# A change to a kernel

A Trainium2 kernel in Tile. Each change is traced through the code before it is run; then its result is given, and at the end why.

## The inputs

From the reference program:

~~~python
D_MODEL = 1024
BATCH = 1
SEQ = 1024
DEPTH = 1
DEC_BATCH = 8
DEC_SEQ = 16
PAST_LEN = 1024
CHUNK = 64
N_PAST_CHUNKS = 8
BAND = (N_PAST_CHUNKS + 1) * CHUNK
HEAD_DIM = 64
ATT_W = D_MODEL // 2
N_HEADS = ATT_W // HEAD_DIM
CONV_CH = D_MODEL - ATT_W
N_CONV_GROUPS = CONV_CH // HEAD_DIM
MIX_W = ATT_W + CONV_CH
PROJ_W = 3 * ATT_W + 3 * CONV_CH
CONV_W = 3
REL_CLIP = 128
D_FF = ((8 * D_MODEL // 3 + 127) // 128) * 128
EPS = 1e-6
NEG_INF = -1e30
SCALE = HEAD_DIM ** -0.5
kernel_name = "hybrid_streaming_encoder_step"
_first_inputs = setup_inputs
_narrow_inputs = setup_inputs
~~~

The reference program's inputs, by name, type and shape:

~~~text
x_prompt: float32 [1, 1024, 1024]
x_sample: float32 [8, 16, 1024]
cache_attn_k: float32 [1, 8, 512, 8, 64]
cache_attn_v: float32 [1, 8, 512, 8, 64]
state_mix_conv: float32 [1, 8, 2, 512]
state_ffn_conv: float32 [1, 8, 2, 5632]
ln1: float32 [1, 1024]
w_in: float32 [1, 1024, 3072]
rel_table: float32 [1, 8, 257]
conv_w: float32 [1, 3, 512]
attn_g: float32 [1, 512]
conv_g: float32 [1, 512]
w_out: float32 [1, 1024, 1024]
ln2: float32 [1, 1024]
w_up: float32 [1, 1024, 5632]
fconv_w: float32 [1, 3, 5632]
fconv_b: float32 [1, 5632]
w_down: float32 [1, 2816, 1024]
final_norm: float32 [1024]
~~~

## The kernel

This version passes the check below. Lines that stand in the diff are not repeated here, as marked.

~~~python
# ... lines 1 to 3 stand in the diff
import concourse.tile as tile
from concourse import mybir
from concourse._compat import with_exitstack
F32 = mybir.dt.float32
R32 = mybir.dt.float32r
AF = mybir.ActivationFunctionType
ALU = mybir.AluOpType
P = 128
D = 1024
KT = 8
NB = 3
BT = 384
TOK = 1152
SEQ = 1024
NS = 8
TS = 16
NF = 22
PAIRS = 4
PAST = 512
NK = PAST + TS
EXT = 2 + SEQ + NS * (TS + 2)
# ... lines 25 to 31 stand in the diff
    smp = t[:, 2 + SEQ :].rearrange("p (s w) -> p s w", w=TS + 2)
    return [((0, 256), t[:, 2 + 768 : 2 + SEQ]), ((256, 384), smp[:, :, 2 : TS + 2])]
def conv_parts(t, b):
    if b < 2:
        return [((0, BT), t[:, b * BT : (b + 1) * BT])]
    smp = t[:, 2 + SEQ : 2 + SEQ + NS * (TS + 2)].rearrange("p (s w) -> p s w", w=TS + 2)
    return [((0, 256), t[:, 768:SEQ]), ((256, 384), smp[:, :, 0:TS])]
def like(ap, ref):
    if len(ref.shape) == 3:
        return ap.rearrange("p (s t) -> p s t", t=TS)
    return ap
@with_exitstack
def body(ctx: ExitStack, tc: tile.TileContext, A: dict):
    nc = tc.nc
    PSUM = bass.MemoryType.PSUM
# ... lines 47 to 53 stand in the diff
    cst = cp.tile([P, C_END], F32, name="cst")
    vecs = cp.tile([P, 36], F32, name="vecs")
    cw = cp.tile([P, 4, 3], F32, name="cw")
    chist = cp.tile([P, 4, NS, 2], F32, name="chist")
    cpst = cp.tile([P, 4, 2], F32, name="cpst")
    fw = cp.tile([P, 2 * NF, 4], F32, name="fw")
    RB = cp.tile([P, TOK], F32, name="RB")
# ... lines 61 to 67 stand in the diff
    smask = cst[:, C_SM : C_SM + 4]
    ln1, ln2, fing = vecs[:, 0:8], vecs[:, 8:16], vecs[:, 16:24]
    again, cgain = vecs[:, 24:28], vecs[:, 28:32]
    def bank(name):
        return pa.tile([P, 512], F32, tag="a", name=name)
    def load_w(src, wh=None, wl=None):
        wr = wp.tile([P, 1024], F32, tag="wr", name="wr")
        sync.dma_start(wr, src)
        if wh is None:
            wh = wp.tile([P, 1024], R32, tag="wh", name="wh")
            wl = wp.tile([P, 1024], R32, tag="wl", name="wl")
        act.activation(wh, wr, AF.Copy)
        vec.tensor_tensor(wl, wr, wh.bitcast(F32), ALU.subtract)
        return wh, wl
    def mm3(ps, lh, ll, rh, rl, start, stop):
        pe.matmul(ps, lh, rh, start=start, stop=False)
        pe.matmul(ps, lh, rl, start=False, stop=False)
        pe.matmul(ps, ll, rh, start=False, stop=stop)
    def unit(w, H, L, b, order=range(KT)):
        wh, wl = w
        ps = bank("pu")[:, :BT]
        for n, k in enumerate(order):
            ks = slice(k * P, (k + 1) * P)
            bs = slice(b * BT, (b + 1) * BT)
# ... lines 92 to 155 stand in the diff
                sq = small("gsq")
                act.activation(sq, src[:, b * BT : (b + 1) * BT], AF.Square)
                pe.matmul(st[32 * b : 32 * b + 32, :BT], ind, sq, start=True, stop=True)
            ve = small("gve")
# ... lines 160 to 167 stand in the diff
                ex = bank("pe")[:, :BT]
                rs = slice(32 * b, 32 * b + 32)
                pe.matmul(ex, selr[rs], yh[rs], start=True, stop=False)
# ... lines 171 to 223 stand in the diff
            sync.dma_start(bt, A["tab"][h])
            pool.memset(bt[0:64, 576:640], NEG)
            pool.memset(bt[64:128, 0:64], NEG)
            return bt
        def softmax(S, bias, n, halves):
            SC = p2.tile([P, 640], F32, tag="P", name="SC", bufs=5)
            nm = p2.tile([P, 1], F32, tag="nm", name="nm", bufs=4)
            l = p2.tile([P, 1], F32, tag="l", name="l", bufs=4)
            if halves:
                m = n // 2
                src = S.rearrange("p (a c) -> p a c", a=2)[:, :, :m]
                dst = SC[:, :n].rearrange("p (a c) -> p a c", a=2)
                bias = bias.rearrange("p (a c) -> p a c", a=2)
            else:
                src, dst = S[:, :n], SC[:, :n]
            vec.tensor_tensor_reduce(
                out=dst, in0=src, in1=bias, scale=-1.0, scalar=3e38, op0=ALU.add, op1=ALU.min, accum_out=nm
            )
# ... lines 242 to 252 stand in the diff
                ks = slice(kt0 * P + off, kt0 * P + off + w)
                pe.matmul(S[:, dst : dst + w], q, KH[:, ks], start=True, stop=False)
# ... lines 255 to 281 stand in the diff
                for s in range(2):
                    sync.dma_start(kc[:, s, :PAST], A["kc"][g, 4 * j + 2 * q + s])
                    t0 = (4 * j + 2 * q + s) * TS
                    pool.tensor_copy(kc[:, s, PAST:], NKt[:, g, t0 : t0 + TS])
                vc = p2.tile([P, 2, 4, P], F32, tag="k4", name="VC", bufs=6)
                for s in range(2):
                    sync.dma_start(vc[:, s], A["vc"][g, 4 * j + 2 * q + s])
                KC.append(kc)
                VC.append(vc)
            qb = QB[j]
            for hd in range(2):
                rs = slice(64 * hd, 64 * hd + 64)
                pool.tensor_copy(
# ... lines 295 to 301 stand in the diff
                        S[32 * s : 32 * s + 32, 512 * hf : 512 * hf + 264],
                        qb[:, s],
                        KC[s // 2][:, s % 2, 264 * hf : 264 * hf + 264],
                        start=True,
# ... lines 306 to 319 stand in the diff
                for s in range(4):
                    pe.matmul(
                        O[32 * s : 32 * s + 32, :P],
                        PT[:, c * P + 32 * s : c * P + 32 * s + 32],
                        VC[s // 2][:, s % 2, c],
                        start=c == 0,
                        stop=False,
                    )
            pe.matmul(O[:, :P], PT[:, 512:640], VS[:, g * P : (g + 1) * P], start=False, stop=True)
            om = p2.tile([P, P], F32, tag="om", name="om")
            vec.scalar_tensor_tensor(om, O[:, :P], l, hmask, ALU.mult, ALU.mult)
# ... lines 331 to 336 stand in the diff
            for b in range(NB):
# ... lines 338 to 343 stand in the diff
            smp = ext[:, 2 + SEQ :].rearrange("p (s w) -> p s w", w=TS + 2)
            pool.tensor_copy(smp[:, :, 0:2], chist[:, j])
            for b in range(NB):
                ps = unit(wu, xh, xl, b)
                bs = slice(b * BT, (b + 1) * BT)
                hu = small("hu")
# ... lines 350 to 355 stand in the diff
            act.activation(cv[:, :CV], ext[:, 0:CV], AF.Copy, scale=cw[:, j, 0:1])
# ... lines 357 to 385 stand in the diff
                for hd in range(2):
# ... lines 387 to 399 stand in the diff
    def bank(name):
        flip[0] ^= 1
        return (pa if flip[0] else pb).tile([P, 512], F32, tag="a", name=name)
# ... lines 403 to 418 stand in the diff
        return ML[k // 4][:, k % 4]
    def h2h(k):
        return H2H[k // 4][:, k % 4]
    def h2l(k):
        return H2L[k // 4][:, k % 4]
    sqa = big3("sqa")
    for c in range(KT):
        w = load_w(A["wout"][c])
        x2 = big3("x2")
        sync.dma_start(x2[:, :TOK].rearrange("p (b t) -> p b t", b=NB), A["x"][:, :, c].rearrange("b p t -> p b t"))
        for b in range(NB):
            ps = unit(w, mh, ml, b)
            bs = slice(b * BT, (b + 1) * BT)
            vec.tensor_tensor(x2[:, bs], ps, x2[:, bs], ALU.add)
        pool.dma_start(x2d[c], x2[:, :TOK])
        act.activation(h2h(c), x2[:, :TOK], AF.Copy, scale=ln2[:, c : c + 1])
        vec.scalar_tensor_tensor(
            h2l(c), x2[:, :TOK], ln2[:, c : c + 1], h2h(c).bitcast(F32), ALU.mult, ALU.subtract
        )
        if c == 0:
            act.activation(sqa[:, :TOK], x2[:, :TOK], AF.Square)
        else:
# ... lines 441 to 461 stand in the diff
    fhist = p3.tile([P, 2 * NF, NS, 2], F32, tag="fhist", name="fhist")
    fpst = p3.tile([P, 2 * NF, 2], F32, tag="fpst", name="fpst")
    sync.dma_start(fhist, A["fhist"])
    U0, U1 = (hp.tile([P, 4 * TOK], R32, tag="H", name=f"U{i}") for i in range(2))
    AHL = [u.rearrange("p (a t) -> p a t", a=2) for u in (U0[:, : 2 * TOK], U0[:, 2 * TOK :], U1[:, : 2 * TOK])]
    W1 = p3.tile([P, 2048], R32, name="W1")
    WD = [(u[:, o : o + 1024], u[:, o + 1024 : o + 2048]) for u, o in ((U1, 2 * TOK), (W1, 0))]
    def up_tile(n):
        w = load_w(A["wup"][n])
        ext = big3("fe")
        pool.memset(ext[:, 0:2], 0.0)
        smp = ext[:, 2 + SEQ :].rearrange("p (s w) -> p s w", w=TS + 2)
        pool.tensor_copy(smp[:, :, 0:2], fhist[:, n])
        for b in range(NB):
            ps = unit(w, h2h, h2l, b)
            for (lo, hi), dst in ext_parts(ext, b):
                vec.tensor_tensor(dst, like(ps[:, lo:hi], dst), like(RB[:, b * BT + lo : b * BT + hi], dst), ALU.mult)
        pool.tensor_copy(fpst[:, n], ext[:, SEQ : SEQ + 2])
        pool.tensor_copy(fhist[:, n], smp[:, :, TS : TS + 2])
        cv = big3("fc")
        act.activation(cv[:, :CV], ext[:, 0:CV], AF.Identity, scale=fw[:, n, 0:1], bias=fw[:, n, 3:4])
        for i in (1, 2):
            vec.scalar_tensor_tensor(cv[:, :CV], ext[:, i : i + CV], fw[:, n, i : i + 1], cv[:, :CV], ALU.mult, ALU.add)
        return cv
    def act_tile(f, dst):
        ga = up_tile(f)
        act.activation(ga[:, :CV], ga[:, :CV], AF.Silu)
        va = up_tile(NF + f)
        m = va
        vec.tensor_tensor(m[:, :SEQ], ga[:, :SEQ], va[:, :SEQ], ALU.mult)
        gs, vs = (
            t[:, 2 + SEQ : 2 + SEQ + NS * (TS + 2)].rearrange("p (s w) -> p s w", w=TS + 2)[:, :, 0:TS] for t in (ga, va)
        )
        ms = ga[:, 0:P]
        vec.tensor_tensor(ms.rearrange("p (s t) -> p s t", t=TS), gs, vs, ALU.mult)
        for src, o, n in ((m, 0, SEQ), (ms, SEQ, P)):
            act.activation(dst[:, 0, o : o + n], src[:, :n], AF.Copy)
            vec.tensor_tensor(dst[:, 1, o : o + n], src[:, :n], dst[:, 0, o : o + n].bitcast(F32), ALU.subtract)
    def down(fs, dst, wd, border=False):
        units = [(c, b) for c in range(KT) for b in range(NB)]
        if border:
            units = [(c, b) for b in range(NB) for c in range(KT)]
        for c, b in units:
            ps = bank("pd")[:, :BT]
            bs = slice(b * BT, (b + 1) * BT)
            for n, (a, w) in enumerate(zip(dst, wd)):
                cs = slice(c * P, (c + 1) * P)
                mm3(ps, w[0][:, cs], w[1][:, cs], a[:, 0, bs], a[:, 1, bs], n == 0, n == len(dst) - 1)
            av = ACC[c // 4][:, c % 4, bs]
            vec.tensor_tensor(av, ps, av, ALU.add)
    prev = None
    for ch in range(NF // 2):
        fs = (2 * ch, 2 * ch + 1)
        dst = [AHL[f % 3] for f in fs]
        for n, f in enumerate(fs):
            act_tile(f, dst[n])
            if n == 0 and prev is not None:
# ... lines 519 to 546 stand in the diff
    i = {k: np.asarray(v) for k, v in inputs.items()}
    f32 = np.float32
    xs = np.concatenate([i["x_prompt"][0], i["x_sample"].reshape(NS * TS, D)], axis=0)
    cols = np.concatenate([np.arange(0, 1024), np.arange(1536, 3072)])
    def col_tiles(w):
        return w.reshape(KT, P, -1, P).transpose(2, 1, 0, 3).reshape(-1, P, KT * P)
# ... lines 553 to 559 stand in the diff
        cst[32 * b, C_SEL : C_SEL + 64] = 1.0
        cst[32 * b + 16, C_SEL + 64 : C_SEL + P] = 1.0
    cst[:, C_HM : C_HM + P] = (r[:, None] // 16 % 2) == (r[None, :] // 64)
    cst[:, C_ST : C_ST + 64] = (r[:, None] // 32 * 16 + r[:, None] % 16) == np.arange(64)[None, :]
    cst[:, C_SM : C_SM + 4] = (r[:, None] // 32) == np.arange(4)[None, :]
    def feat(v):
        return v.reshape(-1, P).T
    vecs = np.concatenate(
        [feat(i["ln1"]), feat(i["ln2"]), feat(i["final_norm"]), feat(i["attn_g"]), feat(i["conv_g"]), np.zeros((P, 4), f32)],
        axis=1,
    )
    tab = i["rel_table"][0]
    tab = tab[:, np.minimum(P + PAST + r[:, None] - np.arange(640)[None, :], 2 * P)]
    wv = i["w_in"][0][:, 1024:1536].reshape(2, 4, P, 2, 256).transpose(3, 0, 2, 1, 4).reshape(2, 2, P, 1024)
    kc = i["cache_attn_k"][0].reshape(NS, PAST, PAIRS, P).transpose(2, 0, 3, 1)
    vc = i["cache_attn_v"][0].reshape(NS, 4, P, PAIRS, P).transpose(3, 0, 2, 1, 4)
    ins = {
        "x": xs.reshape(NB, BT, KT, P).transpose(0, 3, 2, 1),
        "win": col_tiles(i["w_in"][0][:, cols]),
        "wv": wv,
        "wout": col_tiles(i["w_out"][0]),
        "wup": col_tiles(i["w_up"][0]),
        "wdn": i["w_down"][0].reshape(NF, P, D),
        "kc": kc,
        "vc": vc,
        "chist": i["state_mix_conv"][0].reshape(NS, 2, 4, P).transpose(3, 2, 0, 1),
        "fhist": i["state_ffn_conv"][0].reshape(NS, 2, 2 * NF, P).transpose(3, 2, 0, 1),
        "vecs": vecs,
        "cw": i["conv_w"][0].reshape(3, 4, P).transpose(2, 1, 0),
        "fw": np.concatenate([i["fconv_w"][0], i["fconv_b"]], axis=0).reshape(4, 2 * NF, P).transpose(2, 1, 0),
        "tab": tab,
        "cst": cst,
    }
    outs = {
        "y": (NB, P, KT, BT),
        "kout": (PAIRS, P, 640),
        "vout": (P, 5, 512),
        "cpout": (P, 4, 2),
        "csout": (P, 4, NS, 2),
        "fpout": (P, 2 * NF, 2),
        "fsout": (P, 2 * NF, NS, 2),
    }
    ins = {k: np.ascontiguousarray(v) for k, v in ins.items()}
    nc = bacc.Bacc("TRN2", target_bir_lowering=False, num_devices=1)
    A = {}
    for k, v in ins.items():
        A[k] = nc.dram_tensor("in_" + k, v.shape, mybir.dt.from_np(v.dtype), kind="ExternalInput").ap()
    for k, s in outs.items():
        A[k] = nc.dram_tensor("out_" + k, s, F32, kind="ExternalOutput").ap()
    with tile.TileContext(nc) as tc:
        body(tc, A)
    res = run_bass_kernel_spmd(nc, [{"in_" + k: v for k, v in ins.items()}], core_ids=[0]).results[0]
    o = {k: np.asarray(res["out_" + k]) for k in outs}
    y = o["y"].transpose(0, 3, 2, 1).reshape(TOK, D)
    kk = o["kout"].transpose(2, 0, 1).reshape(640, 8, 64)
    vv = o["vout"].transpose(1, 0, 2).reshape(640, 8, 64)
    cs = o["csout"].transpose(2, 3, 1, 0).reshape(NS, 2, 512)
    fs = o["fsout"].transpose(2, 3, 1, 0).reshape(NS, 2, 2 * NF * P)
    c = np.ascontiguousarray
    return (
        c(y[:SEQ][None]),
        c(y[SEQ:].reshape(NS, TS, D)),
        c(kk[None, None, :512]),
        c(vv[None, None, :512]),
        c(o["cpout"].transpose(2, 1, 0).reshape(1, 1, 2, 512)),
        c(o["fpout"].transpose(2, 1, 0).reshape(1, 1, 2, 2 * NF * P)),
        c(kk[512:].reshape(1, NS, TS, 8, 64)),
        c(vv[512:].reshape(1, NS, TS, 8, 64)),
        c(cs[None]),
        c(fs[None]),
    )
~~~

## The check

Each version is built for the chip and then run in the instruction-level simulator with its race detector on. The run must end, and the outputs must be finite and agree with the reference within bounds. A version can fail by a data race, a semaphore race, a deadlock, NaN or inf, wrong values, a read of memory that it has not written, or a refusal by the build. The simulator fills memory that was never written with NaN and refuses most reads of bytes that still belong to an earlier tile. Tile gives a tile its slot at its first write; tiles of one tag take their slots in the order in which the code first writes them, while other ready work may be reordered; a deadlock over slots is found when the kernel is built.

## Change 1, to the kernel above

~~~diff
--- before.py
+++ after.py
@@ -1,3 +1,4 @@
+from collections import deque
 from contextlib import ExitStack
 import numpy as np
 import concourse.bass as bass
@@ -25,7 +26,7 @@
 CV = EXT - 2
 EPS = 1e-6
 NEG = -1e30
-C_ID, C_ONE, C_IND, C_SEL, C_HM, C_ST, C_SM, C_END = 0, 128, 256, 288, 416, 544, 608, 612
+C_ID, C_ONE, C_IND, C_SEL, C_HM, C_ST, C_SM, C_SC, C_END = 0, 128, 129, 161, 289, 417, 481, 485, 486
 def ext_parts(t, b):
     if b < 2:
         return [((0, BT), t[:, 2 + b * BT : 2 + (b + 1) * BT])]
@@ -47,7 +48,7 @@
     act, vec, pool, pe, sync = nc.scalar, nc.vector, nc.gpsimd, nc.tensor, nc.sync
     cp = ctx.enter_context(tc.tile_pool(name="cp", bufs=1))
     wp = ctx.enter_context(tc.tile_pool(name="wp", bufs=2))
-    hp = ctx.enter_context(tc.tile_pool(name="hp", bufs=6))
+    hp = ctx.enter_context(tc.tile_pool(name="hp", bufs=5))
     pa = ctx.enter_context(tc.tile_pool(name="pa", bufs=4, space=PSUM))
     dp = ctx.enter_context(tc.tile_pool(name="dp", bufs=1, space=bass.MemoryType.DRAM))
     x2d = [dp.tile([P, TOK], F32, name=f"x2d{c}", tag=f"x2d{c}") for c in range(KT)]
@@ -61,7 +62,9 @@
     RT = cp.tile([P, 9], F32, name="RT")
     selr = cp.tile([P, P], R32, name="selr")
     ident = cst[:, C_ID : C_ID + P]
-    ones = cst[:, C_ONE : C_ONE + P]
+    selc = cst[:, C_SC : C_SC + 1]
+    allone = cp.tile([P, P], F32, name="allone")
+    pool.memset(allone, 1.0)
     ind = cst[:, C_IND : C_IND + 32]
     hmask = cst[:, C_HM : C_HM + P]
     selt = cst[:, C_ST : C_ST + 64]
@@ -92,64 +95,72 @@
             mm3(ps, wh[:, ks], wl[:, ks], H(k)[:, bs], L(k)[:, bs], n == 0, n == KT - 1)
         return ps
     def rsqrt(tp, ve, out, npart=P, tag="h", width=BT, bufs=4):
-        r = tp.tile([P, width], F32, tag=tag, name="rsr", bufs=bufs)[:npart]
-        t = tp.tile([P, width], F32, tag=tag, name="rst", bufs=bufs)[:npart]
+        r = tp.tile([P, width], F32, tag=tag, name="rsr", bufs=bufs)[:npart, : ve.shape[1]]
+        t = tp.tile([P, width], F32, tag=tag, name="rst", bufs=bufs)[:npart, : ve.shape[1]]
         act.activation(r, ve, AF.Sqrt)
         vec.reciprocal(r, r)
         vec.tensor_tensor(t, r, r, ALU.mult)
         vec.scalar_tensor_tensor(t, t, -0.5, ve, ALU.mult, ALU.mult)
         vec.scalar_tensor_tensor(out, t, 1.5, r, ALU.add, ALU.mult)
-    def token_rstd(tp, s1, out, tag="h"):
-        ps = bank("pr")[:, :BT]
-        pe.matmul(ps, ones, s1, start=True, stop=True)
-        ve = tp.tile([P, BT], F32, tag=tag, name="rve", bufs=4)
-        vec.tensor_scalar(ve, ps, EPS, None, ALU.add)
-        rsqrt(tp, ve, out, tag=tag)
-    def sum8(sq):
-        vec.tensor_tensor(sq[:, 0:4], sq[:, 0:4], sq[:, 4:8], ALU.add)
-        vec.tensor_tensor(sq[:, 0:2], sq[:, 0:2], sq[:, 2:4], ALU.add)
-        vec.tensor_tensor(sq[:, 0], sq[:, 0], sq[:, 1], ALU.add)
-        return sq[:, 0]
+    def rstd_of(tp, rows, weight, rt, bank):
+        n = len(rows)
+        ps = bank("rs")
+        for t, row in enumerate(rows):
+            pe.matmul(ps[:, t : t + 1], row, weight, start=True, stop=True)
+        ve = tp.tile([P, 9], F32, tag="rv", name="ve", bufs=4)[:, :n]
+        vec.tensor_scalar(ve, ps[:, :n], EPS, None, ALU.add)
+        rsqrt(tp, ve, rt, tag="rv", width=9, bufs=4)
+        for lo in range(0, n, 3):
+            ps = bank("rb")
+            for t in range(lo, lo + 3):
+                d = tp.tile([P, P], F32, tag="rd", name="rd", bufs=2)
+                vec.tensor_scalar(d, allone, rt[:, t : t + 1], None, ALU.mult)
+                pe.matmul(ps[:, (t - lo) * P : (t - lo + 1) * P], d, ident, start=True, stop=True)
+            yield lo // 3, ps[:, :BT]
+    def block_rstd(tp, part, sq, rt, bank):
+        st = bank("st")
+        for k in range(KT):
+            c = slice(32 * (k % 4), 32 * (k % 4) + 32)
+            pe.matmul(st[c, :BT], allone[:, :32], sq(k), start=k < 4, stop=k >= 4)
+        act.activation(part, st[:, :BT], AF.Copy)
+        rows = [part[:, t * P : (t + 1) * P] for t in range(3)]
+        ((_, ps),) = rstd_of(tp, rows, selc, rt, bank)
+        return ps
     XH = [hp.tile([P, 4, TOK], R32, tag="H", name=f"XH{i}") for i in range(2)]
     XL = [hp.tile([P, 4, TOK], R32, tag="H", name=f"XL{i}") for i in range(2)]
     def xh(k):
         return XH[k // 4][:, k % 4]
     def xl(k):
         return XL[k // 4][:, k % 4]
-    with tc.tile_pool(name="p1", bufs=2) as p1:
-        for b in range(NB):
-            xr = p1.tile([P, KT, BT], F32, tag="xr", name="xr")
-            for q in range(2):
-                sync.dma_start(xr[:, 4 * q : 4 * q + 4], A["x"][b, :, 4 * q : 4 * q + 4])
-                if b == 0 and q == 0:
-                    pool.dma_start(vecs, A["vecs"])
-                    pool.dma_start(cst, A["cst"])
-            bs = slice(b * BT, (b + 1) * BT)
-            for k in range(KT):
-                act.activation(xh(k)[:, bs], xr[:, k], AF.Copy, scale=ln1[:, k : k + 1])
-                vec.scalar_tensor_tensor(
-                    xl(k)[:, bs], xr[:, k], ln1[:, k : k + 1], xh(k)[:, bs].bitcast(F32), ALU.mult, ALU.subtract
-                )
-            sq = p1.tile([P, KT, BT], F32, tag="sq", name="sq", bufs=1)
-            act.activation(sq, xr, AF.Square)
-            token_rstd(p1, sum8(sq), RB[:, bs])
-        pool.dma_start(cw, A["cw"])
-        pool.dma_start(chist, A["chist"])
-        pool.dma_start(fw, A["fw"])
-        ps = bank("prt")
-        for tt in range(9):
-            pe.matmul(ps[:, tt : tt + 1], RB[:, tt * P : (tt + 1) * P], ident[:, 0:1], start=True, stop=True)
-        vec.tensor_copy(RT, ps[:, :9])
-        vec.tensor_copy(selr, cst[:, C_SEL : C_SEL + P])
-    VF = hp.tile([P, 9, 512], F32, tag="H", name="VF")
     AR = hp.tile([P, 4, TOK], F32, tag="H", name="AR")
     with ExitStack() as s2:
         p2 = s2.enter_context(tc.tile_pool(name="p2", bufs=1))
-        pst = s2.enter_context(tc.tile_pool(name="pst", bufs=2, space=PSUM))
+        pst = s2.enter_context(tc.tile_pool(name="pst", bufs=1, space=PSUM))
         def big(dt=F32, name="t"):
             return p2.tile([P, EXT], dt, tag="t", name=name, bufs=3)
-        def small(name):
-            return p2.tile([P, BT], F32, tag="h", name=name, bufs=4)
+        def small(name, dt=F32):
+            return p2.tile([P, BT], dt, tag="h", name=name, bufs=4)
+        def half(name):
+            return p2.tile([P, 9 * 256], F32, tag="V2", name=name, bufs=2)
+        def load_x(b, late=()):
+            xr = [p2.tile([P, 2, BT], F32, tag="k4", name="xr", bufs=6) for _ in range(4)]
+            for q in range(4):
+                sync.dma_start(xr[q], A["x"][b, :, 2 * q : 2 * q + 2])
+                for f in late[q : q + 1]:
+                    f()
+            return xr
+        def split_x(b, xr):
+            bs = slice(b * BT, (b + 1) * BT)
+            for k in range(KT):
+                v = xr[k // 2][:, k % 2]
+                act.activation(xh(k)[:, bs], v, AF.Copy, scale=ln1[:, k : k + 1])
+                vec.scalar_tensor_tensor(
+                    xl(k)[:, bs], v, ln1[:, k : k + 1], xh(k)[:, bs].bitcast(F32), ALU.mult, ALU.subtract
+                )
+            for q in range(4):
+                act.activation(xr[q], xr[q], AF.Square)
+            ps = block_rstd(p2, small("rp"), lambda k: xr[k // 2][:, k % 2], RT[:, 3 * b : 3 * b + 3], bank)
+            vec.tensor_copy(RB[:, bs], ps)
         def group_norm(src, gain):
             st = bank("pg")
             for b in range(NB):
@@ -160,8 +171,7 @@
             vec.tensor_scalar(ve[:96], st[:96, :BT], EPS, None, ALU.add)
             y = small("gy")
             rsqrt(p2, ve[:96], y[:96], 96)
-            yh = p2.tile([P, BT], R32, tag="h", name="yh", bufs=4)
-            yl = p2.tile([P, BT], R32, tag="h", name="yl", bufs=4)
+            yh, yl = small("yh", R32), small("yl", R32)
             act.activation(yh[:96], y[:96], AF.Copy)
             vec.tensor_tensor(yl[:96], y[:96], yh[:96].bitcast(F32), ALU.subtract)
             for b in range(NB):
@@ -171,53 +181,69 @@
                 pe.matmul(ex, selr[rs], yl[rs], start=False, stop=True)
                 v = src[:, b * BT : (b + 1) * BT]
                 vec.scalar_tensor_tensor(v, v, gain, ex, ALU.mult, ALU.mult)
+        VH = {}
+        def v_tile(hf, w, tt):
+            ps = bank("pv")[:, :256]
+            for k in range(KT):
+                wh, wl = w[k // 4]
+                ks = slice((k % 4) * 256, (k % 4 + 1) * 256)
+                xs = slice(tt * P, (tt + 1) * P)
+                pe.matmul(ps, xh(k)[:, xs], wh[:, ks], start=k == 0, stop=False)
+                pe.matmul(ps, xl(k)[:, xs], wh[:, ks], start=False, stop=False)
+                pe.matmul(ps, xh(k)[:, xs], wl[:, ks], start=False, stop=k == KT - 1)
+            act.activation(VH[hf][:, tt * 256 : (tt + 1) * 256], ps, AF.Copy, scale=RT[:, tt : tt + 1])
+        def v_done(hf):
+            v = VH[hf].rearrange("p (t c) -> p t c", t=9)
+            pool.dma_start(A["vout"][:, :, hf * 256 : (hf + 1) * 256], v[:, 4:9])
+            pool.tensor_copy(VS[:, hf * 256 : (hf + 1) * 256], v[:, 8])
         def v_half(hf):
             w = [load_w(A["wv"][hf, q]) for q in range(2)]
+            VH[hf] = half(f"VH{hf}")
             for tt in range(9):
-                ps = bank("pv")[:, :256]
-                for k in range(KT):
-                    wh, wl = w[k // 4]
-                    ks = slice((k % 4) * 256, (k % 4 + 1) * 256)
-                    xs = slice(tt * P, (tt + 1) * P)
-                    pe.matmul(ps, xh(k)[:, xs], wh[:, ks], start=k == 0, stop=False)
-                    pe.matmul(ps, xl(k)[:, xs], wh[:, ks], start=False, stop=False)
-                    pe.matmul(ps, xh(k)[:, xs], wl[:, ks], start=False, stop=k == KT - 1)
-                act.activation(VF[:, tt, hf * 256 : (hf + 1) * 256], ps, AF.Copy, scale=RT[:, tt : tt + 1])
+                v_tile(hf, w, tt)
+                yield
+            v_done(hf)
         NQ = p2.tile([P, PAIRS, P], F32, name="NQ")
         NKt = p2.tile([P, PAIRS, P], F32, name="NKt")
         VS = p2.tile([P, 512], F32, name="VS")
         QB = [p2.tile([P, 4, 32], F32, name=f"QB{j}") for j in range(2)]
         NP = [p2.tile([P, NS, TS], F32, name=f"NP{j}") for j in range(2)]
-        for j in range(2):
-            pool.memset(QB[j], 0.0)
-            pool.memset(NP[j], 0.0)
+        QK = {}
+        def q_block(w, QF, b):
+            ps = unit(w, xh, xl, b)
+            bs = slice(b * BT, (b + 1) * BT)
+            vec.scalar_tensor_tensor(QF[:, bs], ps, 0.125, RB[:, bs], ALU.mult, ALU.mult)
+        def k_block(w, KF, b):
+            ps = unit(w, xh, xl, b)
+            bs = slice(b * BT, (b + 1) * BT)
+            vec.tensor_tensor(KF[:, bs], ps, RB[:, bs], ALU.mult)
+        def qk_done(g, QF, KF):
+            pool.dma_start(A["kout"][g], KF[:, 512:TOK])
+            pool.tensor_copy(NQ[:, g], QF[:, SEQ:TOK])
+            pool.tensor_copy(NKt[:, g], KF[:, SEQ:TOK])
+            QK[g] = QF, KF
         def project_qk(g):
             wq = load_w(A["win"][g])
             QF = big(name="QF")
             for b in range(NB):
-                ps = unit(wq, xh, xl, b)
-                bs = slice(b * BT, (b + 1) * BT)
-                vec.scalar_tensor_tensor(QF[:, bs], ps, 0.125, RB[:, bs], ALU.mult, ALU.mult)
+                q_block(wq, QF, b)
+                yield
             wk = load_w(A["win"][4 + g])
             KF = big(name="KF")
             for b in range(NB):
-                ps = unit(wk, xh, xl, b)
-                bs = slice(b * BT, (b + 1) * BT)
-                vec.tensor_tensor(KF[:, bs], ps, RB[:, bs], ALU.mult)
-            pool.dma_start(A["kout"][g], KF[:, 512:TOK])
-            pool.tensor_copy(NQ[:, g], QF[:, SEQ:TOK])
-            pool.tensor_copy(NKt[:, g], KF[:, SEQ:TOK])
-            return QF, KF
+                k_block(wk, KF, b)
+                yield
+            qk_done(g, QF, KF)
         def stacks(QF, KF, hd):
             own = slice(64 * hd, 64 * hd + 64)
             oth = slice(64 - 64 * hd, 128 - 64 * hd)
             QS, KH, KL = (p2.tile([P, SEQ], R32, tag="k4", name=n, bufs=6) for n in ("QS", "KH", "KL"))
+            act.activation(KH[own], KF[own, :SEQ], AF.Copy)
+            sync.dma_start(KH[oth].bitcast(F32), KH[own].bitcast(F32))
+            vec.tensor_tensor(KL[own], KF[own, :SEQ], KH[own].bitcast(F32), ALU.subtract)
+            sync.dma_start(KL[oth].bitcast(F32), KL[own].bitcast(F32))
             act.activation(QS[own], QF[own, :SEQ], AF.Copy)
             vec.tensor_tensor(QS[oth], QF[own, :SEQ], QS[own].bitcast(F32), ALU.subtract)
-            act.activation(KH[own], KF[own, :SEQ], AF.Copy)
-            vec.tensor_tensor(KL[own], KF[own, :SEQ], KH[own].bitcast(F32), ALU.subtract)
-            sync.dma_start(KH[oth].bitcast(F32), KH[own].bitcast(F32))
-            sync.dma_start(KL[oth].bitcast(F32), KL[own].bitcast(F32))
             return QS, KH, KL
         def load_bias(h):
             bt = p2.tile([P, 640], F32, tag="P", name="bt", bufs=5)
@@ -242,11 +268,11 @@
             act.activation(SC[:, :n], SC[:, :n], AF.Exp, bias=nm, scale=-1.0, accum_out=l)
             vec.reciprocal(l, l)
             return SC, l
-        def prompt_tile(g, hd, i, st, bt):
+        def prompt_front(i, st, bt):
             QS, KH, KL = st
             kt0 = max(0, i - 4)
             n = (i - kt0 + 1) * P
-            S = pst.tile([P, 1024], F32, tag="st", name="S")
+            S = pst.tile([P, 1024], F32, tag="S", name="S")
             q = QS[:, i * P : (i + 1) * P]
             parts = [(0, 0, n)] if n <= 512 else [(0, 0, 320), (512, 320, 320)]
             for dst, off, w in parts:
@@ -255,27 +281,27 @@
                 pe.matmul(S[:, dst : dst + w], q, KL[:, ks], start=False, stop=True)
             SC, l = softmax(S, bt[:, 640 - n : 640], n, n > 512)
             pool.tensor_scalar(SC[:, :n], SC[:, :n], l, 0.0, ALU.mult, ALU.add)
-            T = pst.tile([P, 1024], F32, tag="st", name="T")
-            for c in range(n // P):
+            return SC, kt0, n // P
+        def prompt_back(SC, n):
+            T = pst.tile([P, 1024], F32, tag="T", name="T")
+            for c in range(n):
                 pe.transpose(T[:, c * P : (c + 1) * P], SC[:, c * P : (c + 1) * P], ident)
-            act.activation(SC[:, :n], T[:, :n], AF.Copy)
-            return SC, kt0, n // P
-        def prompt_head_pair(g, i, st, bts):
-            pt = [prompt_tile(g, hd, i, st[hd], bts[hd]) for hd in range(2)]
+            act.activation(SC[:, : n * P], T[:, : n * P], AF.Copy)
+        def prompt_pv(g, i, pt):
             O = bank("po")
             kt0, n = pt[0][1:]
             for c in range(n):
                 for hd in range(2):
-                    col = (2 * g + hd) * 64
+                    col = (kt0 + c) * 256 + (2 * (g % 2) + hd) * 64
                     pe.matmul(
                         O[64 * hd : 64 * hd + 64, :P],
-                        VF[:, kt0 + c, col : col + 64],
+                        VH[g // 2][:, col : col + 64],
                         pt[hd][0][:, c * P : (c + 1) * P],
                         start=c == 0,
                         stop=c == n - 1,
                     )
             vec.tensor_copy(AR[:, g, i * P : (i + 1) * P], O[:, :P])
-        def sample_unit(g, j):
+        def sample_front(g, j, SB):
             KC, VC = [], []
             for q in range(2):
                 kc = p2.tile([P, 2, NK], F32, tag="k4", name="KC", bufs=6)
@@ -295,7 +321,7 @@
                     qb[rs, :, 16 * hd : 16 * hd + 16],
                     NQ[rs, g, j * 64 : j * 64 + 64].rearrange("p (s t) -> p s t", t=TS),
                 )
-            S = pst.tile([P, 1024], F32, tag="st", name="S")
+            S = pst.tile([P, 1024], F32, tag="S", name="S")
             for hf in range(2):
                 for s in range(4):
                     pe.matmul(
@@ -306,14 +332,15 @@
                         stop=True,
                     )
             SC, l = softmax(S, SB[:, :NK], NK, True)
-            np_ = NP[j]
             for s in range(4):
-                pool.tensor_scalar(np_[:, 4 * j + s], SC[:, PAST:NK], smask[:, s : s + 1], 0.0, ALU.mult, ALU.add)
-            T = pst.tile([P, 1024], F32, tag="st", name="T")
+                pool.tensor_scalar(NP[j][:, 4 * j + s], SC[:, PAST:NK], smask[:, s : s + 1], 0.0, ALU.mult, ALU.add)
+            return SC, l, VC
+        def sample_back(g, j, SC, l, VC):
+            T = pst.tile([P, 1024], F32, tag="T", name="T")
             for c in range(4):
                 pe.transpose(T[:, c * P : (c + 1) * P], SC[:, c * P : (c + 1) * P], ident)
-            pe.transpose(T[:, 512:640], np_.rearrange("p s t -> p (s t)"), ident)
-            PT = p2.tile([P, 640], F32, tag="P", name="PT", bufs=5)
+            pe.transpose(T[:, 512:640], NP[j].rearrange("p s t -> p (s t)"), ident)
+            PT = SC
             act.activation(PT, T[:, :640], AF.Copy)
             O = bank("pso")
             for c in range(4):
@@ -331,6 +358,7 @@
             O2 = bank("pso2")
             pe.matmul(O2[:, :64], om, selt, start=True, stop=True)
             act.activation(AR[:, g, SEQ + 64 * j : SEQ + 64 * j + 64], O2[:, :64], AF.Copy)
+        ZH = {}
         def mixer(j):
             wc = load_w(A["win"][12 + j])
             cf = big(name="cf")
@@ -338,6 +366,7 @@
                 ps = unit(wc, xh, xl, b)
                 bs = slice(b * BT, (b + 1) * BT)
                 vec.tensor_tensor(cf[:, bs], ps, RB[:, bs], ALU.mult)
+                yield
             wu = load_w(A["win"][16 + j])
             ext = big(name="ext")
             pool.memset(ext[:, 0:2], 0.0)
@@ -350,6 +379,7 @@
                 vec.tensor_tensor(hu, ps, RB[:, bs], ALU.mult)
                 for (lo, hi), dst in ext_parts(ext, b):
                     vec.tensor_tensor(dst, like(hu[:, lo:hi], dst), like(cf[:, b * BT + lo : b * BT + hi], dst), ALU.mult)
+                yield
             pool.tensor_copy(cpst[:, j], ext[:, SEQ : SEQ + 2])
             pool.tensor_copy(chist[:, j], smp[:, :, TS : TS + 2])
             cv = big(name="cv")
@@ -357,29 +387,89 @@
             for i in (1, 2):
                 vec.scalar_tensor_tensor(cv[:, :CV], ext[:, i : i + CV], cw[:, j, i : i + 1], cv[:, :CV], ALU.mult, ALU.add)
             wb = load_w(A["win"][8 + j])
+            if j % 2 == 0:
+                ZH[j // 2] = half(f"ZH{j // 2}")
+            z = ZH[j // 2][:, (j % 2) * TOK : (j % 2 + 1) * TOK]
             for b in range(NB):
                 ps = unit(wb, xh, xl, b)
                 bs = slice(b * BT, (b + 1) * BT)
                 zb = small("zb")
                 vec.tensor_tensor(zb, ps, RB[:, bs], ALU.mult)
                 for (lo, hi), c in conv_parts(cv, b):
-                    vec.tensor_tensor(like(ZR[:, j, b * BT + lo : b * BT + hi], c), like(zb[:, lo:hi], c), c, ALU.mult)
-            group_norm(ZR[:, j], cgain[:, j : j + 1])
-        def prompt_attention(g, QF, KF):
+                    vec.tensor_tensor(like(z[:, b * BT + lo : b * BT + hi], c), like(zb[:, lo:hi], c), c, ALU.mult)
+                yield
+            group_norm(z, cgain[:, j : j + 1])
+        fillers = deque()
+        def fill(n):
+            while n > 0 and fillers:
+                try:
+                    next(fillers[0])
+                    n -= 1
+                except StopIteration:
+                    fillers.popleft()
+        def drain():
+            while fillers:
+                fill(1)
+        def prompt_attention(g, rate):
             bts = [load_bias(2 * g + hd) for hd in range(2)]
-            st = [stacks(QF, KF, hd) for hd in range(2)]
+            st = [stacks(*QK[g], hd) for hd in range(2)]
+            todo, prev, owed = [], None, 0.0
             for i in range(8):
-                prompt_head_pair(g, i, st, bts)
-        qk = project_qk(0)
-        v_half(0)
-        prompt_attention(0, *qk)
-        v_half(1)
-        pool.tensor_copy(VS, VF[:, 8])
-        pool.dma_start(A["vout"], VF[:, 4:9])
-        for g in range(1, PAIRS):
-            qk = project_qk(g)
-            prompt_attention(g, *qk)
-        ZR = hp.tile([P, 4, TOK], F32, tag="H", name="ZR")
+                for hd in range(2):
+                    cur = (i, hd, prompt_front(i, st[hd], bts[hd]))
+                    owed += rate
+                    fill(int(owed))
+                    owed -= int(owed)
+                    if prev is not None:
+                        back(g, prev, todo)
+                    prev = cur
+            fill(1)
+            back(g, prev, todo)
+        def back(g, item, todo):
+            i, hd, (SC, kt0, n) = item
+            prompt_back(SC, n)
+            todo.append((SC, kt0, n))
+            if hd == 1:
+                prompt_pv(g, i, todo)
+                todo.clear()
+        def consts():
+            pool.dma_start(vecs, A["vecs"])
+            pool.dma_start(cst, A["cst"])
+        xr = load_x(0, [consts])
+        wq, wk = load_w(A["win"][0]), load_w(A["win"][4])
+        split_x(0, xr)
+        for j in range(2):
+            pool.memset(QB[j], 0.0)
+            pool.memset(NP[j], 0.0)
+        QF, KF = big(name="QF"), big(name="KF")
+        q_block(wq, QF, 0)
+        k_block(wk, KF, 0)
+        split_x(1, load_x(1))
+        q_block(wq, QF, 1)
+        k_block(wk, KF, 1)
+        split_x(2, load_x(2))
+        vec.tensor_copy(selr, cst[:, C_SEL : C_SEL + P])
+        pool.dma_start(cw, A["cw"])
+        pool.dma_start(chist, A["chist"])
+        pool.dma_start(fw, A["fw"])
+        q_block(wq, QF, 2)
+        k_block(wk, KF, 2)
+        qk_done(0, QF, KF)
+        for _ in v_half(0):
+            pass
+        fillers.extend([v_half(1), project_qk(1)])
+        prompt_attention(0, 15 / 16)
+        drain()
+        fillers.append(project_qk(2))
+        prompt_attention(1, 6 / 16)
+        drain()
+        fillers.extend([mixer(0), project_qk(3)])
+        prompt_attention(2, 15 / 16)
+        drain()
+        fillers.append(mixer(1))
+        prompt_attention(3, 9 / 16)
+        fillers.extend([mixer(2), mixer(3)])
+        prev = None
         for g in range(PAIRS):
             SB = p2.tile([P, 640], F32, tag="P", name="SB", bufs=5)
             for s in range(4):
@@ -387,13 +477,21 @@
                     r0 = 32 * s + 16 * hd
                     sync.dma_start(SB[r0 : r0 + 16, :NK], A["tab"][2 * g + hd, 0:TS, :NK])
             for j in range(2):
-                sample_unit(g, j)
-            group_norm(AR[:, g], again[:, g : g + 1])
-            mixer(g)
+                cur = (g, j, *sample_front(g, j, SB))
+                fill(2)
+                if prev is not None:
+                    sample_back(*prev)
+                    if prev[1] == 1:
+                        group_norm(AR[:, prev[0]], again[:, prev[0] : prev[0] + 1])
+                prev = cur
+        fill(1)
+        sample_back(*prev)
+        group_norm(AR[:, 3], again[:, 3:4])
+        drain()
         pool.dma_start(A["cpout"], cpst)
         pool.dma_start(A["csout"], chist)
     ctx2 = ctx.enter_context(ExitStack())
-    hq = ctx2.enter_context(tc.tile_pool(name="hq", bufs=2))
+    hq = ctx2.enter_context(tc.tile_pool(name="hq", bufs=3))
     p3 = ctx2.enter_context(tc.tile_pool(name="p3", bufs=1))
     pb = ctx2.enter_context(tc.tile_pool(name="pb", bufs=4, space=PSUM))
     flip = [0]
@@ -403,16 +501,17 @@
     def big3(name):
         return p3.tile([P, EXT], F32, tag="t", name=name, bufs=4)
     MH, ML = [], []
-    for src in (AR, ZR):
+    zr = [ZH[j // 2][:, (j % 2) * TOK : (j % 2 + 1) * TOK] for j in range(4)]
+    for src in ([AR[:, k] for k in range(4)], zr):
         h_ = hp.tile([P, 4, TOK], R32, tag="H", name="MH")
         l_ = hp.tile([P, 4, TOK], R32, tag="H", name="ML")
         for k in range(4):
-            act.activation(h_[:, k], src[:, k], AF.Copy)
-            vec.tensor_tensor(l_[:, k], src[:, k], h_[:, k].bitcast(F32), ALU.subtract)
+            act.activation(h_[:, k], src[k], AF.Copy)
+            vec.tensor_tensor(l_[:, k], src[k], h_[:, k].bitcast(F32), ALU.subtract)
         MH.append(h_)
         ML.append(l_)
     H2H = [hq.tile([P, 4, TOK], R32, tag="H", name="H2Ha"), hp.tile([P, 4, TOK], R32, tag="H", name="H2Hb")]
-    H2L = [hq.tile([P, 4, TOK], R32, tag="H", name="H2La"), hp.tile([P, 4, TOK], R32, tag="H", name="H2Lb")]
+    H2L = [hq.tile([P, 4, TOK], R32, tag="H", name="H2La"), hq.tile([P, 4, TOK], R32, tag="H", name="H2Lb")]
     def mh(k):
         return MH[k // 4][:, k % 4]
     def ml(k):
@@ -441,21 +540,9 @@
             sq = big3("sq")
             act.activation(sq[:, :TOK], x2[:, :TOK], AF.Square)
             pool.tensor_tensor(sqa[:, :TOK], sqa[:, :TOK], sq[:, :TOK], ALU.add)
-    def token_rstd3(s1, out):
-        ps = bank("pr")[:, :BT]
-        pe.matmul(ps, ones, s1, start=True, stop=True)
-        t4 = big3("rt")
-        ve = t4[:, 0:BT]
-        vec.tensor_scalar(ve, ps, EPS, None, ALU.add)
-        r, t = t4[:, BT : 2 * BT], t4[:, 2 * BT : 3 * BT]
-        act.activation(r, ve, AF.Sqrt)
-        vec.reciprocal(r, r)
-        vec.tensor_tensor(t, r, r, ALU.mult)
-        vec.scalar_tensor_tensor(t, t, -0.5, ve, ALU.mult, ALU.mult)
-        vec.scalar_tensor_tensor(out, t, 1.5, r, ALU.add, ALU.mult)
-    for b in range(NB):
-        bs = slice(b * BT, (b + 1) * BT)
-        token_rstd3(sqa[:, bs], RB[:, bs])
+    rows = [sqa[:, t * P : (t + 1) * P] for t in range(9)]
+    for b, ps in rstd_of(p3, rows, cst[:, C_ONE : C_ONE + 1], RT, bank):
+        vec.tensor_copy(RB[:, b * BT : (b + 1) * BT], ps)
     ACC = [hp.tile([P, 4, TOK], F32, tag="H", name=f"ACC{i}") for i in range(2)]
     for c in range(KT):
         sync.dma_start(ACC[c // 4][:, c % 4], x2d[c])
@@ -519,28 +606,19 @@
                 down(*prev)
         prev = (fs, dst, [load_w(A["wdn"][f], *WD[n]) for n, f in enumerate(fs)])
     down(*prev, border=True)
-    sqa = big3("sqa2")
     sync.dma_start(A["fpout"], fpst)
     sync.dma_start(A["fsout"], fhist)
     for b in range(NB):
         bs = slice(b * BT, (b + 1) * BT)
-        for q in range(2):
-            s3 = [big3("sq3") for _ in range(2)]
-            for h_ in range(2):
-                v = s3[h_][:, : 2 * BT].rearrange("p (a t) -> p a t", a=2)
-                act.activation(v, ACC[q][:, 2 * h_ : 2 * h_ + 2, bs], AF.Square)
-            vec.tensor_tensor(s3[0][:, : 2 * BT], s3[0][:, : 2 * BT], s3[1][:, : 2 * BT], ALU.add)
-            if q == 0:
-                vec.tensor_tensor(sqa[:, bs], s3[0][:, :BT], s3[0][:, BT : 2 * BT], ALU.add)
-            else:
-                vec.tensor_tensor(sqa[:, bs], sqa[:, bs], s3[0][:, :BT], ALU.add)
-                vec.tensor_tensor(sqa[:, bs], sqa[:, bs], s3[0][:, BT : 2 * BT], ALU.add)
-        token_rstd3(sqa[:, bs], RB[:, bs])
+        sq = hq.tile([P, KT, BT], F32, tag="H", name="sq3")
+        for c in range(KT):
+            act.activation(sq[:, c], ACC[c // 4][:, c % 4, bs], AF.Square)
+        ps = block_rstd(p3, big3("rp")[:, :BT], lambda k: sq[:, k], RT[:, 3 * b : 3 * b + 3], bank)
         for c in range(KT):
             av = ACC[c // 4][:, c % 4, bs]
-            vec.scalar_tensor_tensor(av, av, fing[:, c : c + 1], RB[:, bs], ALU.mult, ALU.mult)
-        for q in range(2):
-            sync.dma_start(A["y"][b, :, 4 * q : 4 * q + 4], ACC[q][:, :, bs])
+            vec.scalar_tensor_tensor(av, av, fing[:, c : c + 1], ps, ALU.mult, ALU.mult)
+        for q in range(4):
+            sync.dma_start(A["y"][b, :, 2 * q : 2 * q + 2], ACC[q // 2][:, 2 * (q % 2) : 2 * (q % 2) + 2, bs])
 def kernel(**inputs):
     import concourse.bacc as bacc
     from concourse.bass_utils import run_bass_kernel_spmd
@@ -553,7 +631,8 @@
     cst = np.zeros((P, C_END), f32)
     r = np.arange(P)
     cst[:, C_ID : C_ID + P] = np.eye(P)
-    cst[:, C_ONE : C_ONE + P] = 1.0 / D
+    cst[:, C_ONE] = 1.0 / D
+    cst[::32, C_SC] = 1.0 / D
     cst[:64, C_IND : C_IND + 16] = 1.0 / 64
     cst[64:, C_IND + 16 : C_IND + 32] = 1.0 / 64
     for b in range(4):
~~~

### Trace

1. The diff, in order.
- Constants: `C_ONE` shrinks to one column, `C_SC` is new, `C_END` is 486.
- `hp` 6→5 slots; `allone` is added to `cp`.
- `rsqrt` clips its width. `rstd_of` and `block_rstd` replace `token_rstd` and `sum8`, with tags `rv`, `rd` and banks `rs`, `rb`, `st`.
- Pool p1 is gone; x now loads through tag `k4`. `VF` becomes `VH` in tag `V2` (2 slots), shared with `ZH`.
- `pst` has bufs=1 with tags `S` and `T`. Prompt and sample work are split into front and back, with generators as fillers.
- `hq` goes 2→3, `H2Lb` moves to it, `zr` reads `ZH`, and the final norm uses `block_rstd`.

2. Constants: 0, 128, 129, 129+32=161, 161+128=289, 289+128=417, 417+64=481, 481+4=485, end 486. The host fills `cst[:, C_ONE]` and `cst[::32, C_SC]` with 1/D. The printed uses of `ones` are all removed. No overlap.

3. SBUF during p2, in bytes per partition with 32-byte rounding.
- hp: 5×18432=92160. wp: 6×4096=24576.
- cp: 1952+160+64+256+32+704+4608+64+512+512=8864.
- p2: t 3×4704=14112; h 6144; V2 2×9216=18432; k4 6×4224=25344; P 5×2560=12800; nm and l 256; rv 256; rd 1024; NQ, NKt, VS 6144; QB and NP 2048; om 512. Sum 87072.
- Total 212672. The Trainium skill's SBUF page gives 224−16 KiB = 212992. It fits, but narrowly.

4. Later phase: 92160+24576+8864=125600; hq 55296; p3: t 18816, W1 8192, fhist 2816, fpst 352, rv 256, rd 1024 = 31456. Total 212352. Fits. PSUM: pa 4 banks, S 2, T 2 = 8; later pa 4 and pb 4.

5. `block_rstd`: for k=0..3 the output lies in quadrant k with start; k=4..7 return to the same quadrants without start. Does one start clear another group's bits? The PSUM page states the clear as bank × written quadrants, so quadrants are independent. Every partition of quadrant q then holds the sum for k=q and k=q+4. `selc` picks partitions 0, 32, 64, 96, giving the total over D. All 128 rows of `st` are written before the copy.

6. `rstd_of`: column t gets `row.T @ weight`, token on partition. Each column is a single start matmul; later starts clear bits but keep data, and nothing accumulates afterwards. `d[p,m]=rt[p]`, and `d.T @ ident` gives `rt[n]` on every partition. For n=3 there is one yield, so `((_, ps),) =` unpacks; for n=9, lo=0,3,6. `RT[:, 3b:3b+3]` matches tokens 384b onward, and `v_tile` reads `RT[:, tt]`. For `rv`, ve, r and t need three of four slots. The broadcast result is right.

7. Start-up: `load_x(0)` uses four of six k4 slots; `load_x(1)` takes two and then slots released after the squares and matmuls of b=0. wq and wk hold both wh/wl slots until block 2; `v_half(0)` loads afterwards. `consts` runs at q=0, before `ln1` is read. `allone` is memset before use.

8. P tag: at front (i,0), live are two bt, SC(i−1,0) in `todo`, SC(i−1,1) in `prev`, and the new SC: exactly five. The back then frees two. Does a filler need P? No, fillers use wr/wh/wl, t, h and V2. In the sample phase live are SB, previous SC, current SC; `PT = SC` takes none, and SC columns 0:640 are fully overwritten after the transposes.

9. k4 tag: stacks take six for one attention. In the sample phase the previous unit's two VC plus the current two KC and two VC make six. The older KC are read in their own front, so they are free. No cycle.

10. t tag: QF and KF are read by `stacks` and `qk_done` before the first fill, so mixer(0) may take cf, ext, cv in three slots, then project_qk(3). Fillers run one after another, so v_half(1)'s two weight pairs are finished before project_qk(1) loads. In h, `group_norm` holds at most ve, y, r, t = 4 and contains no yield.

11. V2: VH0, VH1, ZH0, ZH1. ZH0 is first written in mixer(0), during attention(2), when VH0's last readers (attention 1, `vout`, VS) already stand earlier. ZH1 is written in mixer(2), after attention(3) read VH1. Column for g=3, hd=1: (kt0+c)·256+(2·1+1)·64, inside VH1. Good.

12. Fill counts: attention(0) 15 yields = 9+6; attention(1) 6; attention(2) 15; attention(3) 9, and the closing `fill(1)` runs mixer(1)'s norm. The last phase has 18 yields: 16+1, then `drain()`. NP[j]: front(0,0), front(0,1), back(0,0), front(1,0), back(0,1), front(1,1); each NP[j] is read before its rewrite. AR[:, g] is normed after back(g,1).

13. hp: XH, XL, AR fill five. MH and ML take four freed slots, H2Hb takes AR's after its reads, and ACC, U0, U1 take MH/ML's. hq: H2Ha, H2La, H2Lb, later three sq3 after the last up_tile. No slot is asked for early.

14. `zr = [ZH[...]...]` is read after the `with ExitStack() as s2` block has closed p2, and hq and p3 lie over its bytes. Can a new tile overwrite ZH before `act.activation(h_[:, k], src[k], ...)` and the subtraction? H2Ha and H2La need x2, which needs units over all mh and ml, hence after every ZH read. The x2 load into p3 has no such data dependence. It stands later in the code; releases are formed after the whole trace and depend on all accessors, so the late reads should hold ZH's bytes. The Trainium skill does not say whether reading a tile after its pool closes is refused. The bytes themselves still hold ZH.

15. Final norm: `scalar_tensor_tensor(av, av, fing, ps)` has one PSUM tensor input, legal. The y stores cover ACC[q//2] channels 2(q%2) onward, matching `2*q`. sq3 is 12288 bytes in an 18432 slot.

16. Weighing: arithmetic, slots and space close. The riskiest new access is the read of `zr` after p2 is closed; it is closed by `for src in ([AR[:, k] ...], zr):` standing before all hq and p3 writes, with releases that follow all accessors. A pass is forecast, with a refusal or stale bytes at that read as the main doubt.

Verdict before the run: it passes the check (chance of passing: 63 in 100).

### Result

The version passed the check.

## Why change 1 passed

A near version deadlocked:

~~~text
DeadlockException: Deadlock detected!
Tile wr_1685 (needed by I-1686, InstDMACopy from kernel.py::78) is waiting for a slot of tag 'wr' (without tag= or offset=, a tile's tag is its name) of pool 'wp' (bufs=2); all of that tag's slots are held by wr_1192, wr_992.
Tile wh_994 (needed by I-996, InstActivation from kernel.py::82) is waiting for a slot of tag 'wh' (without tag= or offset=, a tile's tag is its name) of pool 'wp' (bufs=2); all of that tag's slots are held by wh_775, wh_781.
[cut]
~~~

From that version to this one:

~~~diff
--- before.py
+++ after.py
@@ -1,5 +1,4 @@
 from collections import deque
 from contextlib import ExitStack
-from itertools import islice
 import numpy as np
 import concourse.bass as bass
@@ -66,4 +65,5 @@
     selc = cst[:, C_SC : C_SC + 1]
     allone = cp.tile([P, P], F32, name="allone")
+    pool.memset(allone, 1.0)
     ind = cst[:, C_IND : C_IND + 32]
     hmask = cst[:, C_HM : C_HM + P]
@@ -439,5 +439,4 @@
         wq, wk = load_w(A["win"][0]), load_w(A["win"][4])
         split_x(0, xr)
-        pool.memset(allone, 1.0)
         for j in range(2):
             pool.memset(QB[j], 0.0)
@@ -459,10 +458,9 @@
         for _ in v_half(0):
             pass
-        v1 = v_half(1)
-        fillers.extend([islice(v1, 4), project_qk(1)])
-        prompt_attention(0, 10 / 16)
+        fillers.extend([v_half(1), project_qk(1)])
+        prompt_attention(0, 15 / 16)
         drain()
-        fillers.extend([v1, project_qk(2)])
-        prompt_attention(1, 11 / 16)
+        fillers.append(project_qk(2))
+        prompt_attention(1, 6 / 16)
         drain()
         fillers.extend([mixer(0), project_qk(3)])
~~~

The easiest place to break is the two-slot pool `wp`, now that generators are interleaved. `v_half` starts with `w = [load_w(A["wv"][hf, q]) for q in range(2)]`. Those two pairs fill both `wh` and both `wl` slots, and `v_tile` reads them until the ninth tile. A `load_w` written between two of those tiles needs a slot that only a later `v_tile` can release.

The near version did this. `fillers.extend([islice(v1, 4), project_qk(1)])` paused `v1` after four tiles, and `project_qk(1)` then called `load_w`. The remaining five tiles came only after `drain()`, through `fillers.extend([v1, project_qk(2)])`. The message shows it: `wh_994` waits while `wh_775` and `wh_781` hold both slots. They are likely the two halves of `v_half(1)`'s weights, and `wh_994` likely the one of `project_qk(1)`. The wait of `wr_1685` likely follows from it, since a raw tile is released only after its activation and subtraction.

Here `fillers.extend([v_half(1), project_qk(1)])` keeps the generator whole, and `fill` moves past `fillers[0]` only on `StopIteration`. All nine tiles therefore precede the next load. The order in which the slots of one tag are taken, that of first writes, comes from the description of the check; the two slots of this pool stand in the message and the code. The diff also moves `pool.memset(allone, 1.0)`, which in the near version stood after `split_x(0, xr)` had read `allone`. That is a second fault, which takes no slot of `wp` and is not named in the printed part of the message.

On a chip. No chip run of this version is shown, and a pass in the simulator leaves that open.

The trace in hindsight. The forecast was right. Step 10 decided it: "Fillers run one after another, so v_half(1)'s two weight pairs are finished before project_qk(1) loads". Recounting gives 212672 and 212352 bytes against about 208 KiB, and fill counts of 15, 6, 15 and 9, then 17 of 18 yields before the last `drain()`. Step 14 rested on an assumption about releases and on reading `ZH` after its pool closes. The pass settles that the build and simulator accept that read here. Step 16 ranked it as the riskiest access, whereas the near run shows the `wp` order as an equally narrow place, closed only in one sentence. The near version has the same late `ZH` read outside the differing lines, and the printed part of its message does not name it.

To carry over. When generators that load weights are interleaved in one filler queue, count for each pause the slots its still-unread tiles hold, and check that, unless the tag has a slot left for it, no other generator's `load_w` on the same tag comes before the paused one's last read.
